# A change to a kernel

A Trainium2 kernel in raw Bass. Each change is traced through the code before it is run; then its result is given, and at the end why.

## The inputs

From the reference program:

~~~python
D_MODEL = 1024
BATCH = 1
SEQ = 1024
DEPTH = 1
DEC_BATCH = 1
DEC_SEQ = 64
PAST_LEN = 512
CHUNK = 64
HEAD_DIM = 64
A_HEADS = 8
A_KV = 2
IDX_HEADS = 4
IDX_DIM = 64
TOPK_MAX = 256
Q_BLOCK = 128
B_HEADS = 8
B_KV = 2
WINDOW = 128
W_CHUNKS = WINDOW // CHUNK
A_WIDTH = A_HEADS * HEAD_DIM
B_WIDTH = B_HEADS * HEAD_DIM
N_BUCKETS = 32
MAX_DISTANCE = 1024
EPS = 1e-6
NEG = -1e30
COL_NAMES = ('a_q', 'a_k', 'a_v', 'a_z', 'i_q', 'i_k', 'i_w', 'b_q', 'b_k', 'b_v', 'b_z', 'g_a', 'g_b')
COL_SIZES = (A_WIDTH, A_KV * HEAD_DIM, A_KV * HEAD_DIM, A_WIDTH, IDX_HEADS * IDX_DIM, IDX_DIM, IDX_HEADS,
             B_WIDTH, B_KV * HEAD_DIM, B_KV * HEAD_DIM, B_WIDTH, D_MODEL, D_MODEL)
IN_WIDTH = sum(COL_SIZES)
kernel_name = 'hybrid_dsa_swa_stream_step'
_drawn_inputs = setup_inputs
def setup_inputs(seed: int = 0) -> dict:
    key = jax.random.key(seed)
    ks = jax.random.split(key, 22)
    f32 = jnp.float32
    def nrm(k, shape, s=1.0):
        return s * jax.random.normal(k, shape, f32)
    wc = min(WINDOW, PAST_LEN)
    return {
        'x_prompt': nrm(ks[0], (BATCH, SEQ, D_MODEL)),
        'x_sample': nrm(ks[1], (DEC_BATCH, DEC_SEQ, D_MODEL)),
        'cache_a_k': nrm(ks[2], (DEPTH, DEC_BATCH, PAST_LEN, A_KV, HEAD_DIM)),
        'cache_a_v': nrm(ks[3], (DEPTH, DEC_BATCH, PAST_LEN, A_KV, HEAD_DIM)),
        'cache_a_ik': nrm(ks[4], (DEPTH, DEC_BATCH, PAST_LEN, IDX_DIM)),
        'cache_b_k': nrm(ks[5], (DEPTH, DEC_BATCH, wc, B_KV, HEAD_DIM)),
        'cache_b_v': nrm(ks[6], (DEPTH, DEC_BATCH, wc, B_KV, HEAD_DIM)),
        'c_prompt': nrm(ks[7], (BATCH, D_MODEL)),
        'c_sample': nrm(ks[8], (DEC_BATCH, D_MODEL)),
        'norm_g': 1.0 + nrm(ks[9], (DEPTH, D_MODEL), 0.05),
        'w_ada': nrm(ks[10], (DEPTH, D_MODEL, 3 * D_MODEL), 0.5 * D_MODEL ** -0.5),
        'b_ada': nrm(ks[11], (DEPTH, 3 * D_MODEL), 0.01),
        'w_in': nrm(ks[12], (DEPTH, D_MODEL, IN_WIDTH), D_MODEL ** -0.5),
        'a_q_norm': 1.0 + nrm(ks[13], (DEPTH, HEAD_DIM), 0.05),
        'a_k_norm': 1.0 + nrm(ks[14], (DEPTH, HEAD_DIM), 0.05),
        'b_q_norm': 1.0 + nrm(ks[15], (DEPTH, HEAD_DIM), 0.05),
        'b_k_norm': 1.0 + nrm(ks[16], (DEPTH, HEAD_DIM), 0.05),
        'b_sinks': nrm(ks[17], (DEPTH, B_HEADS)),
        'rel_bias': nrm(ks[18], (N_BUCKETS, A_HEADS + B_HEADS), 0.5),
        'w_oa': nrm(ks[19], (DEPTH, A_WIDTH, D_MODEL), A_WIDTH ** -0.5),
        'w_ob': nrm(ks[20], (DEPTH, B_WIDTH, D_MODEL), B_WIDTH ** -0.5),
        'w_out': nrm(ks[21], (DEPTH, D_MODEL, D_MODEL), D_MODEL ** -0.5),
    }
def setup_inputs(seed=0):
    import zlib
    import numpy as np
    out = dict(_drawn_inputs(seed))
    spreads = {}
    factors = {'cache_a_k': 5.068,
     'cache_a_v': 3.998,
     'cache_a_ik': 4.492,
     'b_ada': 4.099,
     'a_q_norm': 8.0,
     'b_q_norm': 43.38,
     'b_sinks': 64.0,
     'rel_bias': 6.302}
    for name, (base, spread) in spreads.items():
        noise = np.random.default_rng([zlib.crc32(name.encode()), seed]).standard_normal(out[name].shape)
        drawn = base * np.exp(spread * noise) if base else spread * noise
        out[name] = jnp.asarray(drawn.astype(out[name].dtype))
    for name, factor in factors.items():
        out[name] = (out[name] * factor).astype(out[name].dtype)
    return out
~~~

## The kernel

This version passes the check below. Parts that the changes do not touch are left out, as marked.

~~~python
import concourse.bass as bass
from concourse import mybir
from contextlib import ExitStack
F32 = mybir.dt.float32
F32R = mybir.dt.float32r
BF16 = mybir.dt.bfloat16
I32 = mybir.dt.int32
ALU = mybir.AluOpType
ACT = mybir.ActivationFunctionType
AX = mybir.AxisListType
D = 1024
KD = D // 128
SEQ, DEC, PAST, WIN = 1024, 64, 512, 128
TOK = SEQ + DEC
NT = SEQ // 128 + 1
SAMPLE = NT - 1
HD = 64
CHUNK = 64
IDX_W = 4 * HD + HD + 4
NAT_W = 1536
CW = 512
GROUPS = [(0, 384), (384, 384), (768, 320)]
NEG_BIG = 1e30
TAKEN = -3.0e38
KSEL, KSEL_S = 256, (PAST + DEC) // 4
BIAS_L = 1151
EPS = 1e-6
SBUF0 = 16512
def rows_of(t):
    return DEC if t == SAMPLE else 128
def keys_of(t):
    return PAST + DEC if t == SAMPLE else 128 * (t + 1)
def keys_b(t):
    return WIN + DEC if t == SAMPLE else (128 if t == 0 else 256)
def build_program(nc, t):
    ctx = ExitStack()
    with ctx:
        def at(name, shape, dt, offset):
            return nc.alloc_sbuf_tensor_at(name, shape, dt, offset=SBUF0 + offset)
        def sem(name):
            return ctx.enter_context(nc.semaphore(name))
        PS = ctx.enter_context(nc.psum_tensor("PS", [128, 8, 512], F32))
        def bank(b):
            return PS[:, b, :]
        HH = at("HH", [128, KD, TOK], F32R, 0)
        HL = at("HL", [128, KD, TOK], F32R, 34816)
        WB = 69632
        WH = [at(f"WH{i}", [128, KD, CW], F32R, WB + 32768 * i) for i in range(2)]
        WL = [at(f"WL{i}", [128, KD, CW], F32R, WB + 32768 * i + 16384) for i in range(2)]
        RAW = at("RAW", [128, 4, CW], F32, WB + 65536)
        XB = WB + 65536 + 8192
        XT = at("XT", [128, KD, TOK], F32, XB)
        IQT = at("IQT", [128, 4, TOK], F32R, XB)
        IKT = at("IKT", [128, 2, SEQ], F32R, XB + 17408)
        IKTS = at("IKTS", [128, 2, PAST + DEC], F32R, XB + 25600)
        STG2 = at("STG2", [128, 2, CW], F32, XB + 30208)
        STG = at("STG", [128, 3, CW], F32, XB)
        ZS = at("ZS", [128, 2, 384], F32, XB + 6144)
        ZC = at("ZC", [128, 2, 384], F32, XB + 9216)
        MASK = at("MASK", [128, 5184], BF16, XB + 24448)
        SCB = XB + 34816
        SC = at("SC", [128, 4800], F32, SCB)
        SM = SCB + 19200
        XNAT = [at(f"XN{i}", [128, D], F32, WB + 4096 * i) for i in range(8)] + \
               [at("XN8", [128, D], F32, WB + 32768)]
        WADA = [[at(f"WADA{f}_{k}", [128, D], F32, 34816 * (k // 4) + 17408 * f + 4096 * (k % 4)) for k in range(KD)]
                for f in range(2)]
        ONEH = at("ONEH", [32, BIAS_L], F32, WB + 32768 + 24576)
        BV = at("BV", [16, BIAS_L], F32, SCB + 12288)
        IRAW = at("IRAW", [128, KD, IDX_W], F32, SCB)
        SQJ = at("SQJ", [128, D], F32, WB + 32768 + 4096)
        SQA = at("SQA", [128, D], F32, WB + 32768 + 8192)
        MROW = at("MROW", [128, 2, 256], F32, WB + 32768 + 12288)
        WGATE = [at(f"WGATE{i}", [128, D], F32, XB + 12288 + 4096 * i) for i in range(2)]
        GSB = at("GSB", [128, D // 4], F32, XB + 20480)
        off = [SM]
        def small(name, shape, dt=F32):
            n = 1
            for s in shape[1:]:
                n *= s
            n *= 2 if dt == BF16 else 4
            h = at(name, shape, dt, off[0])
            off[0] += (n + 31) // 32 * 32
            return h
        IDF = small("IDF", [128, 128])
        IDR = small("IDR", [128, 128], F32R)
        IDB = small("IDB", [128, 128], BF16)
        GAM = small("GAM", [128, 4, HD])
        SINK = small("SINK", [128, 8])
        NSINK = small("NSINK", [128, 8])
        CS = small("CS", [128, KD, 2])
        CG = small("CG", [128, KD, 2])
        CSIL = small("CSIL", [128, KD, 32])
        ONE = small("ONE", [1, 32])
        NG = small("NG", [128, KD])
        BADA = small("BADA", [128, 24])
        RELB = small("RELB", [32, 16])
        MOD = small("MOD", [128, 16, 2])
        SCL = small("SCL", [128, KD, 2])
        SS = small("SS", [128, NT])
        RV = at("RV", [128, NT], F32, WB + 32768 + 14336)
        RI = at("RI", [128, NT], I32, WB + 32768 + 14336 + 64)
        RT = at("RT", [128, NT], F32, WB + 32768 + 14336 + 128)
        RY = small("RY", [128, NT])
        IW = small("IW", [128, NT, 4])
        M8 = small("M8", [128, 2, 8])
        NM = small("NM", [128, 2, 8])
        DEN = small("DEN", [128, 2, 8])
        ES = small("ES", [128, 2, 8])
        SD = small("SD", [128, 8])
        RDEN = small("RDEN", [128, 2, 8])
        IN2 = [at(f"IN{i}", [128, 6, 2, HD], F32R, off[0] + 3072 * i) for i in range(2)]
        NIDX = at("NIDX", [128, 2, IDX_W], F32, off[0] + 6144)
        CIK = at("CIK", [128, 4, HD], F32, off[0] + 6144 + 2624)
        SSQ = at("SSQ", [128, NT * 20], F32, off[0] + 9792)
        RVQ = at("RVQ", [128, NT * 20], F32, off[0])
        RIQ = at("RIQ", [128, NT * 20], I32, off[0] + 768)
        RTQ = at("RTQ", [128, NT * 20], F32, off[0] + 1536)
        RYQ = at("RYQ", [128, NT * 20], F32, XB + 23552)
        assert SBUF0 + off[0] + 9792 + 720 <= 229344, off[0]
        BTA = at("BTA", [128, 8, 1024], F32, 0)
        BTB = at("BTB", [128, 8, 256], F32, 32768)
        KTA = at("KTA", [128, 2, 2, SEQ], F32R, 40960)
        KTAS = at("KTAS", [128, 2, 2, PAST + DEC], F32R, 57344)
        QKV = at("QKV", [128, 2, NAT_W], F32, WB)
        QS = at("QS", [128, 16, 2, HD], F32R, WB + 12288)
        KS = at("KS", [128, 4, 4, HD], F32R, WB + 20480)
        QT = [at("QT0", [128, 16, 128], F32R, WB + 24576), at("QT1", [128, 16, 128], F32R, WB + 65536)]
        BT0 = at("BT0", [128, 8, 128], F32, WB + 65536)
        VA0 = at("VA0", [128, 128], F32, SCB + 18432)
        KTB = at("KTB", [128, 2, 2, SEQ], F32R, 102400)
        KTBS = at("KTBS", [128, 2, 2, WIN + DEC], F32R, 118784)
        VA = at("VA", [128, 8, 128], F32, 121856)
        VAS = at("VAS", [128, 5, 128], F32, 125952)
        VB = at("VB", [128, 8, 128], F32, 128512)
        VBS = at("VBS", [128, 2, 128], F32, 132608)
        XNB = at("XNB", [128, 20, HD], F32, XB + 8192)
        XG = at("XG", [128, 20, HD], F32, XB + 13312)
        LG = [at("LG0", [128, 1024], F32, XB), at("LG1", [128, 1024], F32, XB + 4096)]
        PB = [at("PB0", [128, 1024], F32, SCB), at("PB1", [128, 1024], F32, SCB + 4096), at("PB2", [128, 1024], F32, off[0] + 4096)]
        RB = at("RB", [128, 4, 128], F32, 67584)
        RDT = at("RDT", [8, 2, 128], F32, 133632)
        PT = [at("PT0", [128, 1024], F32, SCB + 8192), at("PT1", [128, 1024], F32, SCB + 12288),
              at("PT2", [128, 1024], F32, XB + 18432)]
        KSC = at("KSC", [128, 2, 4, HD], F32R, SCB + 16384)
        ATS = at("ATS", [128, 2, 4, 128], F32, off[0])
        CK = at("CK", [128, 5, 128], F32, off[0] + 8192)
        ZH = at("ZH", [128, KD, TOK], F32R, 0)
        ZL = at("ZL", [128, KD, TOK], F32R, 34816)
        MH = at("MH", [128, KD, TOK], F32R, 69632)
        ML = at("ML", [128, KD, TOK], F32R, 104448)
        ZST = [at(f"ZST{g}", [128, KD, GROUPS[g][1]], F32, (WB, WB + 12288, 122880)[g]) for g in range(3)]
        WOH = [at("WOH0", [128, KD, 128], F32R, 135168), at("WOH1", [128, KD, 128], F32R, XB)]
        WOL = [at("WOL0", [128, KD, 128], F32R, 139264), at("WOL1", [128, KD, 128], F32R, XB + 4096)]
        ORAW = at("ORAW", [128, 2, KD, 128], F32, XB + 8192)
        GT = at("GT", [128, 3, 2, 384], F32, XB + 16384)
        TM = at("TM", [128, 2, 3, 384], F32, XB + 25600)
        GATE = at("GATE", [128, 2, D], F32, SCB)
        YW = 256
        NYC = D // YW
        UH = [at("UH0", [128, KD, YW], F32R, SCB + 8192)] + \
             [at(f"UH{i}", [128, KD, YW], F32R, 16384 * (i - 1)) for i in range(1, NYC)]
        UL = [at("UL0", [128, KD, YW], F32R, off[0])] + \
             [at(f"UL{i}", [128, KD, YW], F32R, 16384 * (i - 1) + 8192) for i in range(1, NYC)]
        UQ = [at("UQ0", [128, 2, YW], F32, SCB + 16384), at("UQ1", [128, 2, YW], F32, off[0] + 8192)]
        URAW = [at(f"URAW{i}", [128, KD, YW], F32, XB + 8192 * i) for i in range(2)]
        XR = at("XR", [128, 3, YW], F32, 57344)
        YT = at("YT", [128, 3, YW], F32, 57344 + 3072)
        YO = at("YO", [128, 3, YW], F32, 57344 + 6144)
        snat = nc.dram_tensor("snat", [TOK, NAT_W], F32).ap()
        gz = nc.dram_tensor("gz", [3 * D, TOK], F32).ap()
        rdd = nc.dram_tensor("rdd", [2 * NT, 8, 128], F32).ap()
        attd = nc.dram_tensor("attd", [D, TOK], F32).ap()
        btad = nc.dram_tensor("btad", [128, 8, 1024], F32).ap()
        btbd = nc.dram_tensor("btbd", [128, 8, 256], F32).ap()
        bvd = nc.dram_tensor("bvd", [16, BIAS_L], F32).ap()
        gated = nc.dram_tensor("gated", [2, D], F32).ap()
# ... lines 178 to 233 left out
        kvc_in = sem("kvc_in")
        rest_in = sem("rest_in")
        bta_in = sem("bta_in")
        zt_in = sem("zt_in")
        qkv_in = [sem(f"qkv_in{i}") for i in range(2)]
        rms_ready = sem("rms_ready")
        xg_ready = sem("xg_ready")
# ... lines 241 to 248 left out
        min_done = sem("min_done")
        exp_done = sem("exp_done")
        tr_pe = sem("tr_pe")
        tev_dve = sem("tev_dve")
        tev_act = sem("tev_act")
        pv_pe = sem("pv_pe")
        sink_sum = sem("sink_sum")
        sink_act = sem("sink_act")
        rden_done = sem("rden_done")
        rdd_out = sem("rdd_out")
        rb_in = sem("rb_in")
        zr_done = sem("zr_done")
        att_done = sem("att_done")
# ... lines 262 to 283 left out
        SOFF = {}
        o = 0
        for tt in range(2, NT):
            SOFF[tt] = o
            o += keys_of(tt)
        MOFF = {}
        o = 0
        for tt in range(NT):
            MOFF[tt] = o
            o += keys_of(tt)
        PARTS = [(0, 128), (128, 512), (512, TOK)]
        SQ_ACT = (1, 3, 4, 5, 6, 7)
        HORDER = [(f, part) for f in range(2) for part in range(3)]
        W_HI = {4: 8, 5: 12}
        GK = KD + 1
        def tcols(tt):
            return slice(128 * tt, 128 * tt + rows_of(tt))
        CHUNKS = [("idx", 0, IDX_W)]
# ... lines 302 to 304 left out
        NCH = len(CHUNKS)
        PIECES = []
# ... lines 307 to 311 left out
        NP = len(PIECES)
        PEND = [len([1 for c, _, _ in PIECES if c <= e]) for e in range(NCH)]
        ZP = [p for p, (c, j, w) in enumerate(PIECES) if w[0] == "z"]
        GATE_AT = {ZP[j]: j for j in range(GK)}
        NAT0 = 4
        STG_Q = [p - NT for p in range(NP)]
        NST = [len([q for q in STG_Q if q >= 0 and q % 3 == i]) for i in range(3)]
        W_FIRST = 4
        def ibank(i):
            return (0, 1, 4, 5)[i] if i < NAT0 else 0
        def pbank(p):
            return (1, 1, 1, 1, 1, 0, 1, 0, 1)[p] if p < NT else (p - 7) % 4
        ITEMS = NT + PAST // 128
        EARLY_ROUNDS = 8
        SCORED = [tt for tt in range(2, NT)]
        SHEADS = [(tt, h) for tt in SCORED for h in range(4)]
        HEADS = [4 * (i % 2) + i // 2 for i in range(8)]
        UNITS = [(tt, br, h) for tt in range(NT) for br in range(2) for h in HEADS]
        NU = len(UNITS)
        OPROJ = [(0, 0), (0, 1), (1, 0), (1, 1), (0, 2), (1, 2)] + [(j, g) for j in range(2, KD) for g in range(3)]
        def unit_keys(u):
            tt, br, _ = UNITS[u]
            return keys_b(tt) if br else keys_of(tt)
        S0, S1 = -23, NU + 9
        TP = {s: [] for s in range(S0, S1)}
        for s in range(S0, S1):
            if 0 <= s - 2 < NU:
                for j in range((unit_keys(s - 2) + 511) // 512):
                    TP[s].append(("P", s - 2, j))
        for tt in range(NT):
            base = 16 * (tt - 1)
            for j in range(4):
                TP[base + 9 + j].append(("Q", tt, j))
            for j in range(2):
                TP[base + 13 + j].append(("K", tt, j))
        for i in range(5):
            TP[16 * (2 + i) + 6].append(("C", i, 0))
        for g in range(2 * NT):
            TP[8 * g + 10].append(("R", g, 0))
        TQ = [(s, x) for s in range(S0, S1) for x in TP[s]]
        TIDX = {x: q for q, (_, x) in enumerate(TQ)}
        EARLY_T = 4
        assert all(TQ[n][1] == ("Q", 0, n) for n in range(EARLY_T))
        PREP0 = {16 * (tt - 1): tt for tt in range(NT)}
        CACHE_STEP = {16 * (2 + i): i for i in range(5)}
        LOAD_AT, NORM_AT, SPLIT_AT = -7, -5, 2
        RB_AT = {8 * g + 11: g for g in range(2 * NT)}
        FIN_AT = {8 * g + 12: g for g in range(2 * NT)}
        ZR_AT, OUT_AT = ({8 * g + (d if g < 2 * NT - 1 else e): g for g in range(2 * NT)} for d, e in ((15, 13), (16, 14)))
        def prep(s, after):
            return PREP0.get(s - after)
        def k_stores(tt):
            return tt + 1 + (tt >= SAMPLE - 1) + (tt >= SAMPLE)
        EV = []
        for q, (_, x) in enumerate(TQ):
            if x[0] == "P" and unit_keys(x[1]) > 512:
                EV.append("SV"[x[2]])
            else:
                EV.append("V" if EV.count("V") <= EV.count("S") else "S")
        def evacs(q):
            return EV[:q + 1].count("V"), EV[:q + 1].count("S")
        def wait_evacs(eng, q):
            v, a = evacs(q)
            if v:
                eng.wait_ge(tev_dve, v)
            if a:
                eng.wait_ge(tev_act, a)
        def wait_evac(eng, q):
            eng.wait_ge(tev_dve if EV[q] == "V" else tev_act, evacs(q)[EV[q] == "S"])
        def last_t(u):
            return TIDX[("P", u, (unit_keys(u) + 511) // 512 - 1)]
        def t_evac(eng, copy, x, done):
            q = TIDX[x]
            eng.wait_ge(tr_pe, q + 1)
            src = bank(4 + q % 2).rearrange("p (b n) -> p b n", b=4)
            if x[0] == "P":
                u, j = x[1], x[2]
                r, nk = rows_of(UNITS[u][0]), unit_keys(u) - 512 * j
                full, part = min(4, nk // 128), nk % 128 if nk < 512 else 0
                dst = PT[u % 3][:, 512 * j:512 * (j + 1)].rearrange("p (b n) -> p b n", b=4)
                if u >= 3:
                    eng.wait_ge(pv_pe, (u - 3) // 2 + 1)
                if full:
                    last = copy(dst[:, 0:full, 0:r], src[:, 0:full, 0:r])
                if part:
                    last = copy(dst[0:part, full, 0:r], src[0:part, full, 0:r])
            elif x[0] == "Q":
                if x[1] == 1:
                    eng.wait_ge(min_done, 8)
                if x[1] >= 2:
                    eng.wait_ge(qk_pe, 16 * (x[1] - 1))
                r = rows_of(x[1])
                last = copy(QT[x[1] % 2][:, 4 * x[2]:4 * x[2] + 4, 0:r], src[:, :, 0:r])
            elif x[0] == "R":
                g, r = x[1], rows_of(x[1] // 2)
                if g >= 2:
                    eng.wait_ge(rdd_out, 16 * (g - 1))
                last = copy(RDT[:, g % 2, 0:r], src[0:8, 0, 0:r])
            else:
                if x[0] == "C":
                    dst = KTAS[:, :, :, 128 * x[1]:128 * (x[1] + 1)] if x[1] < 4 else KTBS[:, :, :, 0:WIN]
                elif x[1] == SAMPLE:
                    dst = KTBS[:, :, :, WIN:WIN + DEC] if x[2] else KTAS[:, :, :, PAST:PAST + DEC]
                else:
                    dst = (KTB if x[2] else KTA)[:, :, :, tcols(x[1])]
                r = rows_of(x[1]) if x[0] == "K" else 128
                last = copy(dst, bank(4 + q % 2).rearrange("p (a b n) -> p a b n", a=2, b=2)[:, :, :, 0:r])
            last.then_inc(done, 1)
        def rsqrt_chain(link, out, ss, v, i, tmp, scale):
            link(nc.vector.tensor_scalar(v, ss, scale, EPS, ALU.mult, ALU.add))
            link(nc.vector.tensor_scalar(i, v.bitcast(I32), 1, None, ALU.arith_shift_right))
            link(nc.vector.tensor_scalar(i, i, -1.0, float(0x5F3759DF), ALU.mult, ALU.add))
            for step in range(3):
                y = out if step else i.bitcast(F32)
                link(nc.vector.tensor_tensor(tmp, y, y, ALU.mult))
                link(nc.vector.tensor_tensor(tmp, tmp, v, ALU.mult))
                link(nc.vector.tensor_scalar(tmp, tmp, -0.5, 1.5, ALU.mult, ALU.add))
                link(nc.vector.tensor_tensor(out, y, tmp, ALU.mult))
        def token_scale(eng, k, a, b):
            for m0, m1, j in ((a, min(b, SEQ), 0), (SEQ, b, 1)):
                if m0 < m1:
                    x = XT[:, k, m0:m1]
                    if eng is nc.vector:
                        last = nc.vector.tensor_scalar(x, x, SCL[:, k, j:j + 1], MOD[:, k, j:j + 1], ALU.mult, ALU.add)
                    else:
                        last = nc.scalar.activation(x, x, ACT.Identity, scale=SCL[:, k, j:j + 1], bias=MOD[:, k, j:j + 1])
            return last
        w_all_v = t["w_all"].rearrange("(k p) n -> p k n", p=128)
        N_SMALL, N_LATE = 3, 4
        block = ctx.enter_context(nc.Block())
        @block.sync
        def _(sp):
            def raw_load(n):
                c, k = n // KD, n % KD
                if c >= NCH:
                    return
                if n >= KD + 4:
                    sp.wait_ge(lo_done, n - 3)
                _, c0, cw = CHUNKS[c]
                sp.dma_start(RAW[:, n % 4, 0:cw], w_all_v[:, k, c0:c0 + cw]).then_inc(raw_in[n % 4], 16)
            def iraw_load(f):
                sp.dma_start(IRAW[:, 4 * f:4 * f + 4, :], w_all_v[:, 4 * f:4 * f + 4, 0:IDX_W]).then_inc(iraw_in[f], 16)
            def wada_load(f, k):
                sp.dma_start(WADA[f][k][:].rearrange("p (t c) -> p t c", t=2),
                             t["w_ada"][128 * k:128 * (k + 1), 0:2 * D].rearrange("p (t c) -> p t c", t=2)[:, :, 512 * f:512 * (f + 1)]
                             ).then_inc(wada_in[f][k], 16)
            def wgate_load(k):
                if k >= GK:
                    return
                if k >= 2:
                    sp.wait_ge(wgate_pe, k - 1)
                if k < KD:
                    sp.dma_start(WGATE[k % 2][:], t["w_ada"][128 * k:128 * (k + 1), 2 * D:3 * D]).then_inc(wgate_in[k % 2], 16)
                else:
                    sp.dma_start(WGATE[k % 2][0:1, :], t["bada_gate"]).then_inc(wgate_in[k % 2], 16)
            def xn_load(tt):
                src = t["x_sample"] if tt == SAMPLE else t["x_prompt"][tcols(tt), :]
                sp.dma_start(XNAT[tt][0:rows_of(tt), :], src).then_inc(x_in[tt], 16)
# ... lines 470 to 494 left out
            for i in range(ITEMS):
# ... lines 496 to 501 left out
                if 0 <= j < NT:
                    sp.wait_ge(nat_copied, j + 1)
                    sp.dma_start(snat[tcols(j), 0:CW], STG2[0:rows_of(j), j % 2, :]).then_inc(stg2_out[j % 2], 16)
                if i < 4:
                    raw_load(2 * KD + i)
# ... lines 507 to 509 left out
            for p, (c, j, w) in enumerate(PIECES):
# ... lines 511 to 519 left out
                if w[0] == "nat":
                    r = rows_of(j)
                    sp.dma_start(snat[tcols(j), CW * (c - 1):CW * c], STG[0:r, q % 3, :]).then_inc(stg_out[q % 3], 16)
                else:
                    b = 4 * (c - 4) + w[1]
                    g0, gn = GROUPS[w[2]]
                    sp.dma_start(gz[128 * b:128 * (b + 1), g0:g0 + gn], STG[:, q % 3, 0:gn]).then_inc(stg_out[q % 3], 16)
                if j < KD:
                    raw_load(KD * (c + 1) + j + 4)
# ... lines 529 to 536 left out
                if c == NCH - 1 and j == 0:
# ... lines 538 to 542 left out
                    for tt in range(2):
                        sp.dma_start(QKV[:, tt, :], snat[tcols(tt), :]).then_inc(qkv_in[tt], 16)
                    for dst, src in ((t["pa_v"], snat[0:SEQ, 640:768]), (t["sa_v"], snat[SEQ:TOK, 640:768]),
                                     (t["pb_v"], snat[SEQ - WIN:SEQ, 1408:1536]),
# ... lines 547 to 556 left out
                if c == NCH - 1 and j == 8:
                    sp.wait_ge(xn4_ready, 1)
                    sp.dma_start(t["pa_k"][tcols(0), :], XNB[:, 8:10, :]).then_inc(k_out, 16)
            sp.wait_ge(piece_pe, NP)
            vp = snat[0:SEQ, :].rearrange("(n p) c -> p n c", p=128)
# ... lines 562 to 575 left out
            def o_load(j):
                if j >= KD:
                    return
                if j >= 2:
                    sp.wait_ge(ow_lo, j - 1)
                sp.dma_start(ORAW[:, j % 2, :, :], wo_v[:, :, 128 * j:128 * (j + 1)]).then_inc(oraw_in[j % 2], 16)
            def z_load(g):
                for i in range(2):
                    sp.wait_ge(att_out[i], 16 * min(3 * (g + 1), NT))
                g0, gn = GROUPS[g]
                sp.dma_start(ZST[g][:], att_v[:, :, g0:g0 + gn]).then_inc(z_in[g], 16)
            def g_load(i):
                j, g = OPROJ[i]
                g0, gn = GROUPS[g]
                for b in range(2):
                    sp.dma_start(GT[:, (i + 2) % 3, b, 0:gn], gz[D * (1 + b) + 128 * j:D * (1 + b) + 128 * (j + 1), g0:g0 + gn]).then_inc(g_in[i % 3], 16)
            def early_loads():
                sp.wait_ge(qs_lo, NT)
                sp.wait_ge(tr_pe, TIDX[("K", SAMPLE, 1)] + 1)
                sp.wait_ge(k_out, 16 * k_stores(SAMPLE))
                sp.wait_ge(xn4_ready, NT)
                z_load(0)
                z_load(1)
                for j in range(2):
                    o_load(j)
            for s in range(S0, S1):
                if s == NU - 14:
                    early_loads()
                if s == NU + 1:
                    sp.wait_ge(exp_done, NU)
                    g_load(0)
                if s == 13:
                    sp.dma_start(BTA[:, :, 0:768], btad[:, :, 0:768]).then_inc(bta_in, 16)
                tt = prep(s, LOAD_AT)
                if tt is not None and tt >= 2:
                    sp.wait_ge(xg_ready, tt - 1)
                    sp.dma_start(QKV[0:rows_of(tt), tt % 2, :], snat[tcols(tt), :]).then_inc(qkv_in[tt % 2], 16)
                if s % 8 == 1 and 9 <= s < NU + 8:
                    g = s // 8 - 1
                    r = rows_of(g // 2)
                    if g >= 2:
                        sp.wait_ge(att_out[g % 2], 16 * (g // 2))
                    sp.dma_start(ATS[:, g % 2, :, 0:r],
                                 gz[512 * (g % 2):512 * (g % 2) + 512, tcols(g // 2)].rearrange("(b p) n -> p b n", p=128)).then_inc(zt_in, 16)
                if s in RB_AT:
                    g = RB_AT[s]
                    r = rows_of(g // 2)
                    wait_evac(sp, TIDX[("R", g, 0)])
                    sp.dma_start(rdd[g, :, 0:r], RDT[:, g % 2, 0:r]).then_inc(rdd_out, 16)
                if s - 1 in RB_AT:
                    g = RB_AT[s - 1]
                    r = rows_of(g // 2)
                    sp.wait_ge(rdd_out, 16 * (g + 1))
                    if g >= 1:
                        sp.wait_ge(zr_done, g)
                    for kv in range(2):
                        sp.dma_start(RB[HD * kv:HD * (kv + 1), :, 0:r],
                                     bass.AP(rdd.tensor, 1024 * g + 512 * kv, [[0, HD], [128, 4], [1, r]])).then_inc(rb_in, 16)
                tt = prep(s, SPLIT_AT)
                if tt is not None:
                    r = rows_of(tt)
                    if tt >= 1:
                        sp.wait_ge(xn4_ready, tt + 1)
                        dst = t["sa_k"] if tt == SAMPLE else t["pa_k"][tcols(tt), :]
                        sp.dma_start(dst, XNB[0:r, 8:10, :]).then_inc(k_out, 16)
                    if tt == SAMPLE:
                        sp.dma_start(t["sb_k"][WIN - DEC:WIN, :], XNB[0:r, 18:20, :]).then_inc(k_out, 16)
                    if tt == SAMPLE - 1:
                        sp.dma_start(t["pb_k"], XNB[0:r, 18:20, :]).then_inc(k_out, 16)
                if s in OUT_AT:
                    g = OUT_AT[s]
                    tt, br = g // 2, g % 2
                    sp.wait_ge(zr_done, g + 1)
                    sp.dma_start(attd[512 * br:512 * (br + 1), tcols(tt)].rearrange("(b p) n -> p b n", p=128),
                                 ATS[:, g % 2, :, 0:rows_of(tt)]).then_inc(att_out[g % 2], 16)
            z_load(2)
# ... lines 652 to 669 left out
            def u_load(c):
                if c >= 3:
                    sp.wait_ge(u_lo, KD * (c - 1))
                sp.dma_start(URAW[c % 2][:], wout_v[:, :, YW * c:YW * (c + 1)]).then_inc(uraw_in[c % 2], 16)
            def x_load(i):
                if i >= NYC * NT:
                    return
                c, tt = i // NT, i % NT
                if i >= 3:
                    sp.wait_ge(y_add, i - 2)
                src = t["x_sample"] if tt == SAMPLE else t["x_prompt"][tcols(tt), :]
                sp.dma_start(XR[0:rows_of(tt), i % 3, :], src[:, YW * c:YW * (c + 1)]).then_inc(xr_in[i % 3], 16)
# ... lines 682 to 699 left out
        def u_low(pool, c):
            for k in range(KD):
                pool.wait_ge(u_hi, KD * c + k + 1)
                nc.gpsimd.tensor_tensor(UL[c][:, k, :], URAW[c % 2][:, k, :], UH[c][:, k, :].bitcast(F32), ALU.subtract).then_inc(u_lo, 1)
        @block.gpsimd
        def _(pool):
            def w_lo(n):
                c, k = n // KD, n % KD
                if c >= NCH:
                    return
                cw = CHUNKS[c][2]
                pool.wait_ge(hi_done, n + 1)
                raw = RAW[:, n % 4, 0:cw] if c else IRAW[:, k, :]
                nc.gpsimd.tensor_tensor(WL[c % 2][:, k, 0:cw], raw,
                                        WH[c % 2][:, k, 0:cw].bitcast(F32), ALU.subtract).then_inc(lo_done, 1)
# ... lines 715 to 750 left out
            def wo_low(j):
                pool.wait_ge(ow_hi, j + 1)
                nc.gpsimd.tensor_tensor(WOL[j % 2][:], ORAW[:, j % 2, :, :], WOH[j % 2][:].bitcast(F32), ALU.subtract).then_inc(ow_lo, 1)
# ... lines 754 to 835 left out
        def _(act):
# ... lines 837 to 864 left out
            def idx_out(i):
                r = rows_of(i)
                act.wait_ge(idx_pe, i + 1)
                if i >= 2:
                    act.wait_ge(ik_out[i % 2], 16 * (i // 2))
                    act.wait_ge(idx_lo, i - 1)
                nc.scalar.activation(NIDX[0:r, i % 2, :], bank(ibank(i))[0:r, 0:IDX_W], ACT.Copy).then_inc(idx_evac, 1)
# ... lines 872 to 893 left out
            def relus(tt):
                for h in range(4):
                    n = SHEADS.index((tt, h))
                    r, nk = rows_of(tt), keys_of(tt)
                    act.wait_ge(score_pe, n + 1)
                    v = PS[0:r, 4 + 2 * (n % 2):6 + 2 * (n % 2), :].rearrange("p b n -> p (b n)")[:, 0:nk]
                    nc.scalar.activation(v, v, ACT.Relu, scale=HD ** -0.5 * 0.5).then_inc(relu_done, 1)
# ... lines 901 to 946 left out
            def bias_table(j):
                if j < 4:
                    cols, dst, first = slice(256 * j, 256 * j + 256), btad, 127 + 256 * j
                else:
                    cols, dst, first = slice(0, 256), btbd, 8 * BIAS_L + 895
                act.wait_ge(bvd_out, 16)
                nc.scalar.dma_start(dst[:, :, cols].rearrange("p h j -> h p j"),
                                    bass.AP(bvd.tensor, first, [[BIAS_L, 8], [-1, 128], [1, 256]])).then_inc(bias_out, 16)
# ... lines 955 to 982 left out
            def attention_high(g, half):
                g0, gn = GROUPS[g]
                act.wait_ge(z_in[g], 16)
                ks = slice(4 * half, 4 * half + 4)
                nc.scalar.activation(ZH[:, ks, g0:g0 + gn], ZST[g][:, ks, :], ACT.Copy).then_inc(az_hi, 1)
            for s in range(S0, S1):
# ... lines 989 to 991 left out
                if s == 32:
                    act.wait_ge(rest_in, 96)
                for x in TP[s]:
                    if EV[TIDX[x]] == "S" and TIDX[x] != 1:
                        t_evac(act, nc.scalar.copy, x, tev_act)
                if 0 <= s < NU:
                    u = s
                    tt, br, h = UNITS[u]
                    r, nk = rows_of(tt), unit_keys(u)
                    act.wait_ge(min_done, u + 1)
                    if u >= 3:
                        act.wait_ge(tr_pe, last_t(u - 3) + 1)
                    nc.scalar.activation(PB[u % 3][0:r, 0:nk], LG[u % 2][0:r, 0:nk], ACT.Exp, scale=-1.0,
                                         bias=NM[0:r, br, h:h + 1], accum_out=DEN[0:r, br, h:h + 1]).then_inc(exp_done, 1)
                if s == NU - 3:
                    act.wait_ge(oraw_in[0], 16)
                    act.wait_ge(qk_pe, NU - 16)
                    nc.scalar.activation(WOH[0][:], ORAW[:, 0, :, :], ACT.Copy).then_inc(ow_hi, 1)
                if s in (NU - 1, NU + 1):
                    act.wait_ge(min_done, NU - 8)
                    attention_high(0, int(s == NU + 1))
                if s % 16 == 0 and 16 <= s <= NU:
                    g = s // 16 - 1
                    act.wait_ge(sink_sum, g + 1)
                    nc.scalar.activation(ES[0:rows_of(g), 0, :], SD[0:rows_of(g), :], ACT.Exp).then_inc(sink_act, 1)
                if s in CACHE_STEP:
# ... lines 1018 to 1022 left out
                    last.then_inc(cache_hi, 1)
            act.wait_ge(min_done, NU)
            act.wait_ge(pv_pe, NU // 2)
            for half in range(2):
                attention_high(1, half)
# ... lines 1028 to 1050 left out
        def _(dve):
            V = nc.vector
            steps = [0]
            def link(ins):
                steps[0] += 1
                ins.then_inc(dve_step, 1)
                dve.wait_ge(dve_step, steps[0])
# ... lines 1058 to 1101 left out
            def h_low(q, n):
                f, part = HORDER[q]
                a, b = PARTS[part]
                k = 4 * f + n
                dve.wait_ge(hh_done, 4 * q + n + 1)
                V.tensor_tensor(HL[:, k, a:b], XT[:, k, a:b], HH[:, k, a:b].bitcast(F32), ALU.subtract).then_inc(hl_done, 1)
            def idx_high(i):
                r = rows_of(i)
                slot = IN2[i % 2]
                if i >= 2:
                    dve.wait_ge(idx_t, i - 1)
                dve.wait_ge(idx_evac, i + 1)
                V.tensor_copy(slot[0:r, 0:4, 0, :], NIDX[0:r, i % 2, 0:256].rearrange("p (h d) -> p h d", h=4))
                V.tensor_copy(IW[0:r, i, :], NIDX[0:r, i % 2, 320:324])
                V.tensor_copy(slot[0:r, 4, :, :], NIDX[0:r, i % 2, 256:320].unsqueeze(1).broadcast_to([r, 2, HD])).then_inc(idx_hi, 1)
# ... lines 1117 to 1144 left out
            def pick_rounds(tiles, rounds, unroll, last=True):
                n = len(tiles)
                with dve.Fori(0, rounds // unroll):
                    for un in range(unroll):
                        for a, tt in enumerate(tiles):
                            r, w = rows_of(tt), SC[0:rows_of(tt), SOFF[tt]:SOFF[tt] + keys_of(tt)]
                            if un > 0:
                                dve.wait_ge(sel_step, 2 * n * un - n + a + 1)
                            V.max(M8[0:r, a, :], w).then_inc(sel_step, 1)
                        for a, tt in enumerate(tiles):
                            r, w = rows_of(tt), SC[0:rows_of(tt), SOFF[tt]:SOFF[tt] + keys_of(tt)]
# ... lines 1156 to 1162 left out
            def mask(tt):
                r, nk = rows_of(tt), keys_of(tt)
                V.tensor_scalar(MASK[0:r, MOFF[tt]:MOFF[tt] + nk], SC[0:r, SOFF[tt]:SOFF[tt] + nk],
                                -2.0e38, NEG_BIG, ALU.is_gt, ALU.mult).then_inc(mask_done, 1)
# ... lines 1167 to 1189 left out
            def attention_low(q):
                g, ks = q // 2, slice(4 * (q % 2), 4 * (q % 2) + 4)
                g0, gn = GROUPS[g]
                dve.wait_ge(az_hi, q + 1)
                V.tensor_tensor(ZL[:, ks, g0:g0 + gn], ZST[g][:, ks, :], ZH[:, ks, g0:g0 + gn].bitcast(F32), ALU.subtract).then_inc(az_lo, 1)
            for s in range(S0, S1):
                if s == NU + 2:
                    dve.wait_ge(qk_pe, NU)
                    attention_low(0)
                if s == NU + 4:
# ... lines 1200 to 1214 left out
                if 0 <= s < NU:
# ... lines 1216 to 1225 left out
                    if u >= 2:
                        dve.wait_ge(exp_done, u - 1)
                    v = PS[0:r, 2 * (u % 2):2 * (u % 2) + 2, :].rearrange("p b n -> p (b n)")[:, 0:nk]
                    V.tensor_tensor_reduce(out=LG[u % 2][0:r, 0:nk], in0=v, in1=bias, scale=1.0, scalar=init,
                                           op0=ALU.add, op1=ALU.min, accum_out=NM[0:r, br, h:h + 1]).then_inc(min_done, 1)
                if s % 16 == 0 and 16 <= s <= NU:
                    g = s // 16 - 1
                    r = rows_of(g)
# ... lines 1234 to 1236 left out
                    V.tensor_tensor(SD[0:r, :], NM[0:r, 1, :], SINK[0:r, :], ALU.add).then_inc(sink_sum, 1)
                for x in TP[s]:
                    if EV[TIDX[x]] == "V":
                        t_evac(dve, V.tensor_copy, x, tev_dve)
                if s % 8 == 1 and 9 <= s <= NU + 1:
                    g = s // 8 - 1
                    tt, br = g // 2, g % 2
                    r = rows_of(tt)
                    dve.wait_ge(exp_done, 8 * (g + 1))
                    if br:
                        dve.wait_ge(sink_act, tt + 1)
                        link(V.tensor_tensor(DEN[0:r, 1, :], DEN[0:r, 1, :], ES[0:r, 0, :], ALU.add))
                    if g >= 2:
                        dve.wait_ge(tr_pe, TIDX[("R", g - 2, 0)] + 1)
                    V.reciprocal(RDEN[0:r, br, :], DEN[0:r, br, :]).then_inc(rden_done, 1)
                if s in FIN_AT:
                    g = FIN_AT[s]
                    r = rows_of(g // 2)
                    dve.wait_ge(pv_pe, 4 * (g + 1))
                    dve.wait_ge(zt_in, 16 * (g + 1))
                    z = ATS[:, g % 2, :, 0:r]
                    V.tensor_tensor(z, bank(6 + g % 2).rearrange("p (b n) -> p b n", b=4)[:, :, 0:r], z, ALU.mult).then_inc(att_done, 1)
            attention_low(2)
# ... lines 1260 to 1284 left out
        def _(pe):
            T = nc.tensor
            def three(out, wh, wl, mh, ml, first, last):
                T.matmul(out, wh, mh, start=first, stop=False)
                T.matmul(out, wh, ml, start=False, stop=False)
                return T.matmul(out, wl, mh, start=False, stop=last)
            def ada(f, k):
                pe.wait_ge(wada_in[f][k], 16)
                for c in range(4):
                    last = T.matmul(PS[32 * c:32 * c + 32, 2 + f, 0:256], CSIL[:, k, :], WADA[f][k][:, 256 * c:256 * (c + 1)],
                                    start=(k == 0), stop=(k == KD - 1))
                if k == KD - 1:
                    last.then_inc(ada_done, 1)
            def mod_transposes(f):
                pe.wait_ge(mrow_ready, f + 1)
                for b in range(2):
                    last = T.transpose(bank(6 + f)[:, 128 * b:128 * (b + 1)], MROW[:, f, 128 * b:128 * (b + 1)], IDF[:])
                last.then_inc(mod_pe, 1)
            def project(i, f):
                r = rows_of(i)
                part = [q for q in range(3) if PARTS[q][1] >= 128 * i + r][0]
                pe.wait_ge(lo_done, 4 * (f + 1))
                pe.wait_ge(hl_done, 12 * f + 4 * part + 4)
                if i >= NAT0:
                    pe.wait_ge(idx_evac, 1 if i == NAT0 else i)
                for k in range(4 * f, 4 * f + 4):
                    last = three(bank(ibank(i))[0:r, 0:IDX_W], HH[:, k, tcols(i)], HL[:, k, tcols(i)],
                                 WH[0][:, k, 0:IDX_W], WL[0][:, k, 0:IDX_W], k == 0, k == KD - 1)
                if f == 1:
                    last.then_inc(idx_pe, 1)
            def ada_gate(k):
                pe.wait_ge(wgate_in[k % 2], 16 * (k // 2 + 1))
                if k == 0:
                    pe.wait_ge(acc_done, len(SHEADS))
                for c in range(4):
                    w = WGATE[k % 2][:, 256 * c:256 * (c + 1)] if k < KD else WGATE[k % 2][0:1, 256 * c:256 * (c + 1)]
                    last = T.matmul(PS[32 * c:32 * c + 32, 6, 0:256], CSIL[:, k, :] if k < KD else ONE[:], w,
                                    start=(k == 0), stop=(k == GK - 1))
                last.then_inc(wgate_pe, 1)
            def bias_rows(i):
                n = min(512, BIAS_L - 512 * i)
                T.matmul(bank((4, 5, 7)[i])[0:16, 0:n], RELB[:], ONEH[:, 512 * i:512 * i + n], start=True, stop=True).then_inc(bias_pe, 1)
            def x_transposes(tt):
                r = rows_of(tt)
                pe.wait_ge(xn_ready, tt + 1)
                for half in range(2):
                    q = 2 * tt + half
                    if q >= 2:
                        pe.wait_ge(xt_evac, q - 1)
                    for b in range(4):
                        k = 4 * half + b
                        last = T.transpose(bank(q % 2)[:, 128 * b:128 * b + r], XNAT[tt][0:r, 128 * k:128 * (k + 1)], IDF[0:r, 0:r])
                    last.then_inc(xt_pe, 1)
# ... lines 1338 to 1358 left out
            def score_head(tt, h):
                r, nk = rows_of(tt), keys_of(tt)
                keys = IKTS if tt == SAMPLE else IKT
                n = SHEADS.index((tt, h))
                if n >= 2:
                    pe.wait_ge(acc_done, n - 1)
                for b in range(0, nk, 512):
                    m = min(512, nk - b)
                    out = PS[0:r, 4 + 2 * (n % 2) + b // 512, 0:m]
                    for part in range(2):
                        last = T.matmul(out, IQT[:, h, tcols(tt)], keys[:, part, b:b + m], start=(part == 0), stop=(part == 1))
                last.then_inc(score_pe, 1)
            def piece(p, quarters=range(4)):
# ... lines 1372 to 1383 left out
                H, L = WH[c % 2], WL[c % 2]
# ... lines 1385 to 1395 left out
            def score(tt, p):
                for h in range(4):
                    if h == 0:
                        if p is not None:
                            piece(p, [0])
                        pe.wait_ge(idx_tev, ITEMS if tt == SAMPLE else tt + 1)
                    score_head(tt, h)
                    if p is not None and h >= 1:
                        piece(p, [h])
# ... lines 1405 to 1433 left out
            def transposes(x):
# ... lines 1435 to 1438 left out
                if x[0] == "P":
                    u = x[1]
                    tt = UNITS[u][0]
                    r, nk = rows_of(tt), unit_keys(u)
                    pe.wait_ge(exp_done, u + 1)
                    for b in range(4 * x[2], min(4 * x[2] + 4, (nk + 127) // 128)):
                        m = min(128, nk - 128 * b)
                        last = T.transpose(out[0:m, 128 * (b % 4):128 * (b % 4) + r], PB[u % 3][0:r, 128 * b:128 * b + m], IDF[0:r, 0:r])
                elif x[0] == "R":
                    g, r = x[1], rows_of(x[1] // 2)
                    pe.wait_ge(rden_done, g + 1)
                    last = T.transpose(out[0:8, 0:r], RDEN[0:r, g % 2, :], IDF[0:r, 0:r])
                else:
# ... lines 1452 to 1473 left out
            for s in range(S0, S1):
# ... lines 1475 to 1506 left out
                if 0 <= s - 3 < NU and s % 2 == 0:
# ... lines 1508 to 1515 left out
                    for b in range(kb):
                        m = min(128, nk - 128 * b)
                        for kv in range(2):
# ... lines 1519 to 1523 left out
                            last = T.matmul(PS[half, 6 + br, 128 * h:128 * h + r], v, PT[(u + kv) % 3][0:m, 128 * b:128 * b + r],
                                            start=(b == 0), stop=(b == kb - 1))
                    last.then_inc(pv_pe, 1)
            for i in range(3 * KD):
                j, g = OPROJ[i]
# ... lines 1529 to 1553 left out
_OUTS = [((1, SEQ, D)), ((1, DEC, D)),
         (1, 1, SEQ, 2, HD), (1, 1, SEQ, 2, HD), (1, 1, SEQ, HD), (1, 1, WIN, 2, HD), (1, 1, WIN, 2, HD),
         (1, 1, DEC, 2, HD), (1, 1, DEC, 2, HD), (1, 1, DEC, HD), (1, 1, WIN, 2, HD), (1, 1, WIN, 2, HD)]
_OUT_NAMES = ["y_prompt", "y_sample", "pa_k", "pa_v", "pa_ik", "pb_k", "pb_v", "sa_k", "sa_v", "sa_ik", "sb_k", "sb_v"]
_OUT_SHAPES = [(SEQ, D), (DEC, D), (SEQ, 128), (SEQ, 128), (SEQ, HD), (WIN, 128), (WIN, 128),
               (DEC, 128), (DEC, 128), (DEC, HD), (WIN, 128), (WIN, 128)]
def kernel(**inputs):
# ... lines 1561 to 1571 left out
    def cols(v):
        return np.ascontiguousarray(v.reshape(-1, 128).T)
# ... lines 1574 to 1594 left out
    for name, a in arrays.items():
        a = np.ascontiguousarray(a)
        ins[f"in_{name}"] = a
        t[name] = nc.dram_tensor(f"in_{name}", a.shape, mybir.dt.from_np(a.dtype), kind="ExternalInput").ap()
    for name, shape in zip(_OUT_NAMES, _OUT_SHAPES):
        t[name] = nc.dram_tensor(f"out_{name}", shape, F32, kind="ExternalOutput").ap()
# ... lines 1601 to 1604 left out
~~~

## The check

Each version is built for the chip and then run in the instruction-level simulator with its race detector on. The run must end, and the outputs must be finite and agree with the reference within bounds. A version can fail by a data race, a semaphore race, a deadlock, NaN or inf, wrong values, a read of memory that it has not written, or a refusal by the build. The simulator fills memory that was never written with NaN and refuses most reads of bytes that still belong to an earlier tile. The race detector takes semaphore waits and drains, with what follows from them, as order. Queue order serves between TensorE's matmuls and transposes, except in the row-tile case below; on another engine it does not order a compute instruction's write after an earlier compute instruction's read, whatever the distance. It also counts as data races, when nothing orders them, two engines on one PSUM bank and 32-partition quadrant, reads included; two matmuls from different row tiles of one tiling mode into one bank and quadrant; and two Pool instructions in which different Q7 cores both read or both write the same 16 partitions, the cores being counted from each operand's start partition. A wait on an engine's compute instruction covers its earlier compute instructions. Most reads of SBUF or PSUM bytes last written under another tensor's name are refused, padding included.

## Change 1, to the kernel above

~~~diff
--- before.py
+++ after.py
@@ -234,7 +234,7 @@
         kvc_in = sem("kvc_in")
         rest_in = sem("rest_in")
         bta_in = sem("bta_in")
-        zt_in = sem("zt_in")
+        zt_in = [sem(f"zt_in{i}") for i in range(2)]
         qkv_in = [sem(f"qkv_in{i}") for i in range(2)]
         rms_ready = sem("rms_ready")
         xg_ready = sem("xg_ready")
@@ -255,7 +255,7 @@
         sink_sum = sem("sink_sum")
         sink_act = sem("sink_act")
         rden_done = sem("rden_done")
-        rdd_out = sem("rdd_out")
+        rdd_out = [sem(f"rdd_out{i}") for i in range(2)]
         rb_in = sem("rb_in")
         zr_done = sem("zr_done")
         att_done = sem("att_done")
@@ -326,7 +326,9 @@
         SCORED = [tt for tt in range(2, NT)]
         SHEADS = [(tt, h) for tt in SCORED for h in range(4)]
         HEADS = [4 * (i % 2) + i // 2 for i in range(8)]
-        UNITS = [(tt, br, h) for tt in range(NT) for br in range(2) for h in HEADS]
+        UNITS = [(0, br, h) for br in range(2) for h in HEADS]
+        UNITS += [(tt, br, HEADS[2 * i + n]) for tt in range(1, NT) for i in range(4) for br in range(2) for n in range(2)]
+        GEND = [max(u for u, x in enumerate(UNITS) if x[:2] == (g // 2, g % 2)) + 1 for g in range(2 * NT)]
         NU = len(UNITS)
         OPROJ = [(0, 0), (0, 1), (1, 0), (1, 1), (0, 2), (1, 2)] + [(j, g) for j in range(2, KD) for g in range(3)]
         def unit_keys(u):
@@ -347,7 +349,7 @@
         for i in range(5):
             TP[16 * (2 + i) + 6].append(("C", i, 0))
         for g in range(2 * NT):
-            TP[8 * g + 10].append(("R", g, 0))
+            TP[GEND[g] + 2].append(("R", g, 0))
         TQ = [(s, x) for s in range(S0, S1) for x in TP[s]]
         TIDX = {x: q for q, (_, x) in enumerate(TQ)}
         EARLY_T = 4
@@ -355,9 +357,8 @@
         PREP0 = {16 * (tt - 1): tt for tt in range(NT)}
         CACHE_STEP = {16 * (2 + i): i for i in range(5)}
         LOAD_AT, NORM_AT, SPLIT_AT = -7, -5, 2
-        RB_AT = {8 * g + 11: g for g in range(2 * NT)}
-        FIN_AT = {8 * g + 12: g for g in range(2 * NT)}
-        ZR_AT, OUT_AT = ({8 * g + (d if g < 2 * NT - 1 else e): g for g in range(2 * NT)} for d, e in ((15, 13), (16, 14)))
+        RD_AT, RB_AT, FIN_AT = ({GEND[g] + d: g for g in range(2 * NT)} for d in (1, 3, 4))
+        ZR_AT, OUT_AT = ({GEND[g] + (d if g < 2 * NT - 1 else e): g for g in range(2 * NT)} for d, e in ((7, 6), (8, 7)))
         def prep(s, after):
             return PREP0.get(s - after)
         def k_stores(tt):
@@ -405,7 +406,7 @@
             elif x[0] == "R":
                 g, r = x[1], rows_of(x[1] // 2)
                 if g >= 2:
-                    eng.wait_ge(rdd_out, 16 * (g - 1))
+                    eng.wait_ge(rdd_out[g % 2], 16 * (g // 2))
                 last = copy(RDT[:, g % 2, 0:r], src[0:8, 0, 0:r])
             else:
                 if x[0] == "C":
@@ -610,22 +611,22 @@
                 if tt is not None and tt >= 2:
                     sp.wait_ge(xg_ready, tt - 1)
                     sp.dma_start(QKV[0:rows_of(tt), tt % 2, :], snat[tcols(tt), :]).then_inc(qkv_in[tt % 2], 16)
-                if s % 8 == 1 and 9 <= s < NU + 8:
-                    g = s // 8 - 1
+                if s in RD_AT:
+                    g = RD_AT[s]
                     r = rows_of(g // 2)
                     if g >= 2:
                         sp.wait_ge(att_out[g % 2], 16 * (g // 2))
                     sp.dma_start(ATS[:, g % 2, :, 0:r],
-                                 gz[512 * (g % 2):512 * (g % 2) + 512, tcols(g // 2)].rearrange("(b p) n -> p b n", p=128)).then_inc(zt_in, 16)
+                                 gz[512 * (g % 2):512 * (g % 2) + 512, tcols(g // 2)].rearrange("(b p) n -> p b n", p=128)).then_inc(zt_in[g % 2], 16)
                 if s in RB_AT:
                     g = RB_AT[s]
                     r = rows_of(g // 2)
                     wait_evac(sp, TIDX[("R", g, 0)])
-                    sp.dma_start(rdd[g, :, 0:r], RDT[:, g % 2, 0:r]).then_inc(rdd_out, 16)
+                    sp.dma_start(rdd[g, :, 0:r], RDT[:, g % 2, 0:r]).then_inc(rdd_out[g % 2], 16)
                 if s - 1 in RB_AT:
                     g = RB_AT[s - 1]
                     r = rows_of(g // 2)
-                    sp.wait_ge(rdd_out, 16 * (g + 1))
+                    sp.wait_ge(rdd_out[g % 2], 16 * (g // 2 + 1))
                     if g >= 1:
                         sp.wait_ge(zr_done, g)
                     for kv in range(2):
@@ -999,6 +1000,8 @@
                     tt, br, h = UNITS[u]
                     r, nk = rows_of(tt), unit_keys(u)
                     act.wait_ge(min_done, u + 1)
+                    if h == 0 and tt >= 1:
+                        act.wait_ge(rden_done, 2 * tt + br - 1)
                     if u >= 3:
                         act.wait_ge(tr_pe, last_t(u - 3) + 1)
                     nc.scalar.activation(PB[u % 3][0:r, 0:nk], LG[u % 2][0:r, 0:nk], ACT.Exp, scale=-1.0,
@@ -1238,11 +1241,11 @@
                 for x in TP[s]:
                     if EV[TIDX[x]] == "V":
                         t_evac(dve, V.tensor_copy, x, tev_dve)
-                if s % 8 == 1 and 9 <= s <= NU + 1:
-                    g = s // 8 - 1
+                if s in RD_AT:
+                    g = RD_AT[s]
                     tt, br = g // 2, g % 2
                     r = rows_of(tt)
-                    dve.wait_ge(exp_done, 8 * (g + 1))
+                    dve.wait_ge(exp_done, GEND[g])
                     if br:
                         dve.wait_ge(sink_act, tt + 1)
                         link(V.tensor_tensor(DEN[0:r, 1, :], DEN[0:r, 1, :], ES[0:r, 0, :], ALU.add))
@@ -1252,8 +1255,8 @@
                 if s in FIN_AT:
                     g = FIN_AT[s]
                     r = rows_of(g // 2)
-                    dve.wait_ge(pv_pe, 4 * (g + 1))
-                    dve.wait_ge(zt_in, 16 * (g + 1))
+                    dve.wait_ge(pv_pe, GEND[g] // 2)
+                    dve.wait_ge(zt_in[g % 2], 16 * (g // 2 + 1))
                     z = ATS[:, g % 2, :, 0:r]
                     V.tensor_tensor(z, bank(6 + g % 2).rearrange("p (b n) -> p b n", b=4)[:, :, 0:r], z, ALU.mult).then_inc(att_done, 1)
             attention_low(2)
~~~

### Trace

1. Hunks in order.
   - `zt_in` becomes two semaphores.
   - `rdd_out` becomes two semaphores.
   - `UNITS` interleaves the branches from tile 1 on, and `GEND` is new.
   - The "R" transposes move to `GEND[g] + 2`.
   - `RD_AT`, `RB_AT`, `FIN_AT`, `ZR_AT` and `OUT_AT` are formed from `GEND`.
   - The RDT evacuation waits per slot.
   - The SP loads of ATS and stores of RDT use the slot semaphores.
   - ACT gains a `rden_done` wait before some exps (DEN).
   - DVE's reciprocal block runs at `RD_AT`.
   - FIN waits `GEND[g] // 2` on `pv_pe` and uses the slotted `zt_in`.

2. Order by hand. `HEADS` is 0,4,1,5,2,6,3,7. Tile 0 stays 8 units of branch 0, then 8 of branch 1. In tile tt >= 1, branch 0 takes offsets 0,1,4,5,8,9,12,13 and branch 1 takes 2,3,6,7,10,11,14,15. So GEND is 8, 16, 30, 32, ..., 142, 144, or 16tt+14 and 16tt+16. The dict keys stay distinct: RD at 9, 17, 31, 33, ..., 143, 145. FIN ends at 148, ZR at 149 and 150, OUT at 150 and 151. `S1` is 153, so every entry runs.

3. Do pairs still match the PV matmul? It runs at even s; with `0 <= s - 3` and `PT[(u + kv) % 3]` its pair is u = s-4 and u+1. Both members share br, and the heads are i and i+4, so kv is 0 and 1. `GEND[g] // 2` for g=2 is 15, covering pairs up to units 28,29; the last branch-0 unit of tile 1 is 29. For g=17 it is 72, all pairs. The count is exact.

4. DEN reuse. The exp of tile tt, branch br, head 0 overwrites `DEN[:, br, 0]`, which the reciprocal of g = 2(tt-1)+br reads. That reciprocal makes `rden_done` 2tt+br-1, the number awaited. Head 0 is the first unit of its branch, so later heads follow the wait. For tt=1: u=16 awaits 1 (DVE step 9), u=18 awaits 2 (step 17). For tt=8: 15 and 16, at steps 127 and 129, against units 128 and 130. The read of DEN is closed.

5. Can that wait hang? At DVE step 16tt+1 the reciprocal needs `exp_done` 16tt and `sink_act` tt. ACT gives both by its step 16tt, before unit 16tt+2. Of ACT, DVE's min of unit 16tt+1 asks only `exp_done` 16tt. The cycle is not there.

6. NM branch 1 is now overwritten at unit 16tt+2, only two steps after `V.tensor_tensor(SD[0:r, :], NM[0:r, 1, :]...` at step 16tt. Is that write ordered after the read on DVE? The `exp_done` wait alone does not do it, since ACT issues exp 16tt before its `sink_sum` wait. Step 16tt+1 has g=2tt-1, so `dve.wait_ge(sink_act, tt + 1)` with the old tile runs first. That activation waited on `sink_sum`, so the read has finished. The same wait covers SD and ES. The tensor engine's accumulations are not involved.

7. SP slots. RDT slot g%2 is rewritten after `rdd_out[g % 2]` reaches 16*(g//2), all earlier stores of that parity; the load into RB awaits 16*(g//2+1). The counts agree for g=0 (16), g=2 (32), g=17 (144). Stores of g=2tt and 2tt+1 may now overlap, at steps 16tt+17 and 16tt+19. The Trainium skill's DMA page says two DMAs in flight that share one semaphore can let a wait pass early, and the split avoids that. `zt_in` has the same counts; within a parity, the next ATS load waits `att_out` of g-2.

8. RB has one buffer. For odd g at step 16tt+20 SP awaits `zr_done` g, from Pool at 16tt+21. Does Pool then need SP beyond that point? The QKV load of the next tiles was at 16tt+9 and the k store at 16tt+18, both earlier on SP. FIN of the even group is at DVE step 16tt+18. The last case is SP at 148 with Pool at 149: FIN 16 is at 146, and the `rb_in` loads for 16 were issued at 146. The stall is finite. `rb_in` is never raised by two groups at once, provided Pool's left-out ZR lines await it.

9. Banks 6 and 7. PV of branch 0 and 1 now alternate between banks, and FIN reads bank 6+g%2. FIN of g=2tt at step 16tt+18 reads bank 6 while PE may write bank 7, a different bank. The next write to bank 6 is PE step 16tt+20, and to bank 7 step 16tt+22 against FIN at 16tt+20. The wait on `att_done` before a branch's first PV lies in lines 1508 to 1515, left out. Keyed by tile, branch and head it holds; keyed by u//8 it would not cover bank 7. The printed lines do not decide it.

10. K and Q readiness. Branch 1 starts at unit 16tt+2 rather than 16tt+8. Q of tile tt is transposed at steps 16tt-7 to 16tt-4 and K at 16tt-3 and 16tt-2, all before either branch. PE's waits are in lines 1475 to 1506, left out. The QT slot wait `qk_pe` 16*(tt-1) counts whole tiles and stays right.

11. Tile 0 overlays. QT1 shares bytes with BT0, guarded by `min_done, 8`. Tile 0 keeps its old order, so eight mins still end the BT0 reads.

12. The tail: `act.wait_ge(min_done, NU - 8)` formerly meant that branch 0 had finished with BTA. Now branch-0 units 136, 137, 140 and 141 come after it, while ZH overlays BTA at byte 0. Is ZH written too soon? In step NU-1 ACT first runs exp 143, with `act.wait_ge(min_done, u + 1)`, 144. That precedes `attention_high(0, 0)`, so all BTA reads are done. The second half, at NU+1, comes later still.

13. Other tail overlays. ZL waits `qk_pe` NU, and DVE step 145 awaits `exp_done` 144, so BTB reads are finished. WOH0 over QT1 waits `qk_pe` 128, when tile 7 is done. `z_load(1)` at 130 needs tile 5; its OUT is at 104. `z_load(2)` needs all `att_out`, issued by 151.

14. Build side: no new tensor or operand, three more semaphores net with GEND's counts plain integers. The early assertion on the first four TQ entries is untouched, since R starts at step 10.

15. Weighing. No printed line fails. The riskiest new access is the early overwrite of NM and DEN for branch 1, closed by `sink_act` and `rden_done`. The residual risk is a data race from an unseen PE wait on bank 7 or on K. A pass is forecast.

Verdict before the run: it passes the check (chance of passing: 73 in 100).

### Result

The version passed the check. It also gave the right result on a Trainium2 chip.

## Why change 1 passed

A near version failed with a semaphore race:

~~~text
SemaphoreRace: DVE (I-4651) waits for semaphore $191 zt_in >= 48, which can be met by SP (I-678) (incremented it to 48) and also by SP (I-680) (incremented it to 64): on hardware the wait may pass after either.
~~~

From that version to this one (the hunks that bear on the fault; 3 others are left out):

~~~diff
--- before.py
+++ after.py
@@ -235,5 +235,5 @@
         rest_in = sem("rest_in")
         bta_in = sem("bta_in")
-        zt_in = sem("zt_in")
+        zt_in = [sem(f"zt_in{i}") for i in range(2)]
         qkv_in = [sem(f"qkv_in{i}") for i in range(2)]
         rms_ready = sem("rms_ready")
@@ -618,14 +618,14 @@
                         sp.wait_ge(att_out[g % 2], 16 * (g // 2))
                     sp.dma_start(ATS[:, g % 2, :, 0:r],
-                                 gz[512 * (g % 2):512 * (g % 2) + 512, tcols(g // 2)].rearrange("(b p) n -> p b n", p=128)).then_inc(zt_in, 16)
+                                 gz[512 * (g % 2):512 * (g % 2) + 512, tcols(g // 2)].rearrange("(b p) n -> p b n", p=128)).then_inc(zt_in[g % 2], 16)
                 if s in RB_AT:
                     g = RB_AT[s]
                     r = rows_of(g // 2)
                     wait_evac(sp, TIDX[("R", g, 0)])
-                    sp.dma_start(rdd[g, :, 0:r], RDT[:, g % 2, 0:r]).then_inc(rdd_out, 16)
+                    sp.dma_start(rdd[g, :, 0:r], RDT[:, g % 2, 0:r]).then_inc(rdd_out[g % 2], 16)
                 if s - 1 in RB_AT:
                     g = RB_AT[s - 1]
                     r = rows_of(g // 2)
-                    sp.wait_ge(rdd_out, 16 * (g + 1))
+                    sp.wait_ge(rdd_out[g % 2], 16 * (g // 2 + 1))
                     if g >= 1:
                         sp.wait_ge(zr_done, g)
@@ -1257,5 +1257,5 @@
                     r = rows_of(g // 2)
                     dve.wait_ge(pv_pe, GEND[g] // 2)
-                    dve.wait_ge(zt_in, 16 * (g + 1))
+                    dve.wait_ge(zt_in[g % 2], 16 * (g // 2 + 1))
                     z = ATS[:, g % 2, :, 0:r]
                     V.tensor_tensor(z, bank(6 + g % 2).rearrange("p (b n) -> p b n", b=4)[:, :, 0:r], z, ALU.mult).then_inc(att_done, 1)
~~~

Interleaving the branches puts the ATS loads of a tile's two groups close together. In tile 1, g=2 loads at step 31 and g=3 at step 33, before FIN of g=2 at step 34. The g=3 load waits only `att_out[1]` >= 16, the store of g=1, so nothing orders it after DVE's wait or after the increments of the g=2 load that this wait counts.

With one `zt_in`, that wait is 16*(2+1) = 48. The near version's message names it: SP I-678 raises the count to 48 and I-680 to 64, likely g=2 and g=3. The rule comes from the message, and the Trainium skill's DMA page gives the mechanism: two DMAs in flight on one semaphore can mix increments, so 48 could arrive with g=2's data incomplete.

In the passing version g=2 uses `zt_in[0]` and g=3 uses `zt_in[1]`. FIN waits `zt_in[g % 2], 16 * (g // 2 + 1)`. The next load on a slot, g+2, waits `att_out[g % 2]` for the store of g, which follows `zr_done`, and so likely FIN of g (Pool's lines are left out).

The kernel before the change was safe with one semaphore because OUT of g, waiting `zr_done, g + 1` at step 8g+16, preceded the next load at 8g+17.

The trace in hindsight. Step 7 decided it, naming the shared-semaphore hazard and the `att_out` wait, but it placed the overlap on the wrong DMAs. Its "Stores of g=2tt and 2tt+1 may now overlap" is false: at step 16tt+18 SP waits `rdd_out` for g=2tt before issuing the next store at 16tt+19. The loads that overlap are those of ATS, at 16tt+15 and 16tt+17. Step 14's "three more semaphores net" is false: two are added, one each for `zt_in` and `rdd_out`. Step 15 ranked NM and DEN riskiest; `zt_in` was where the near version broke. Steps 8 to 10 rested on left-out Pool and PE lines; the pass settles the bank 7 and K/Q doubts for the checker, and the correct chip run agrees.

To carry over. When a reordering lets the next DMA on a shared semaphore issue before the consumer's wait for the previous one, check that some wait still orders it after the previous DMA's completion, or that each buffer slot has its own semaphore whose next use waits for that slot's consumer.
